# A change to a kernel

A Trainium2 kernel in raw Bass. Each change is traced through the code before it is run; then its result is given, and at the end why.

## The inputs

From the reference program:

~~~python
D_MODEL = 1024
BATCH = 1
SEQ = 256
DEPTH = 2
HEAD_DIM = 64
NA_HEADS = 8
DIFF_HEADS = 4
GQA_Q_HEADS = 8
GQA_KV_HEADS = 2
BRANCH_WIDTH = 512
N_BRANCHES = 3
D_FF = 2816
GRID_W = 64
NA_WIN_ROWS = 8
NA_WIN_COLS = 16
WINDOW = 128
BLOCK = 128
T5_BUCKETS = 32
T5_MAX_DIST = 128
T5_HEADS = DIFF_HEADS + GQA_Q_HEADS
NEG_INF = -1e30
EPS = 1e-6
PROJ_SPLITS = (
    NA_HEADS * HEAD_DIM, NA_HEADS * HEAD_DIM, NA_HEADS * HEAD_DIM,
    DIFF_HEADS * 2 * HEAD_DIM, DIFF_HEADS * 2 * HEAD_DIM, DIFF_HEADS * 2 * HEAD_DIM,
    GQA_Q_HEADS * HEAD_DIM, GQA_KV_HEADS * HEAD_DIM, GQA_KV_HEADS * HEAD_DIM,
)
W_IN_COLS = sum(PROJ_SPLITS)
PROJ_OFFSETS = tuple(sum(PROJ_SPLITS[:i + 1]) for i in range(len(PROJ_SPLITS) - 1))
DEPTH_2 = 1
CTX_LEN = 256
ATTN_HEADS = 8
ATTN_KV_HEADS = 2
GQA_GROUP = ATTN_HEADS // ATTN_KV_HEADS
RET_HEADS = 4
RET_QK_DIM = 64
RET_V_DIM = 128
ATTN_WIDTH = ATTN_HEADS * HEAD_DIM
RET_WIDTH = RET_HEADS * RET_V_DIM
PROJ_DIM = sum(PROJ_SIZES)
def setup_inputs(seed=0):
    out = dict(first_inputs(seed))
    for name, value in second_inputs(seed + 1).items():
        if name != "x":
            out[name + "_2"] = value
    return out
def setup_inputs(seed=0):
    import zlib
    import numpy as np
    out = dict(_drawn_inputs(seed))
    spreads = {}
    factors = {'b_gate': 8.0,
     'na_rpb': 3.671,
     'diff_subln_g': 3.543,
     'gqa_sink': 8.0,
     'b_ada_2': 5.007,
     'norm1_g_2': 3.627,
     'attn_q_norm_2': 8.0,
     'attn_k_norm_2': 8.0,
     'ret_gn_g_2': 5.542,
     'ret_gn_b_2': 8.0,
     'norm2_g_2': 3.077,
     'moe_b_grp_2': 8.0,
     'moe_b_exp_2': 7.673}
    for name, (base, spread) in spreads.items():
        noise = np.random.default_rng([zlib.crc32(name.encode()), seed]).standard_normal(out[name].shape)
        drawn = base * np.exp(spread * noise) if base else spread * noise
        out[name] = jnp.asarray(drawn.astype(out[name].dtype))
    for name, factor in factors.items():
        out[name] = (out[name] * factor).astype(out[name].dtype)
    return out
~~~

## The kernel

This version passes the check below. Parts that the changes do not touch are left out, as marked.

~~~python
import math
from contextlib import ExitStack
import numpy as np
import concourse.bass as bass
from concourse import mybir
ALU = mybir.AluOpType
ACT = mybir.ActivationFunctionType
F32 = mybir.dt.float32
FR = mybir.dt.float32r
U32 = mybir.dt.uint32
I32 = mybir.dt.int32
AX = mybir.AxisListType
P = 128
T = 256
TT = T // P
D = 1024
KD = D // P
DEPTH = 2
FF_BLOCKS = 2816 // 256
BR = 3
HD = 64
NA_H, DIFF_H, GQA_H = 8, 4, 8
NEG = -1e30
EPS = 1e-6
NA_ROWS = 7
NA_RUN = 5 * P + 64
EXPERTS, GROUPS, PER_GROUP = 32, 4, 8
TOP_K = 2
# ... lines 29 to 35 stand in the diff
PAIRS = 4
MOE_PAIRS = 8
DOWN = 7
AHEAD = 0
FAR_AHEAD = 8
PIECE = 1024
WORK = 4
# ... lines 43 to 49 left out
CONST_N = _at
CONST_KEPT = CONST_N - 512
CONST_MOE = CONST_N
# ... lines 53 to 59 left out
def constants():
# ... lines 61 to 72 left out
    row, col = (t // 64).astype(np.float32), (t % 64).astype(np.float32)
# ... lines 74 to 92 left out
    first = np.array([8, 12, 16, 23, 32, 46, 64, 91])
# ... lines 94 to 102 left out
def stream_plan():
    plan = []
# ... lines 105 to 148 left out
    def step(self, k=1):
        self.n += k
        return self.n - 1
def build(nc, I, out):
    ctx = ExitStack()
    with ctx:
        def sb(name, shape, dt=F32):
            return ctx.enter_context(nc.sbuf_tensor(name, shape, dt))
        def ev(name):
            return ctx.enter_context(nc.semaphore(name))
        ps = ctx.enter_context(nc.psum_tensor("ps", [P, 8, 512], F32))
        W = sb("W", [P, RAW, PIECE])
        WH = sb("WH", [P, PAIRS, PIECE], FR)
        WL = sb("WL", [P, PAIRS, PIECE], FR)
        xT = sb("xT", [P, KD, T])
        with nc.sbuf_tensor("mT_split", [P, 2, PIECE], FR) as mT_split:
            pass
        mT = sb("mT", [P, KD, T])
        rs = sb("rs", [P, T])
        rstd = sb("rstd", [P, T])
        C = sb("C", [P, CONST_KEPT])
        ones = sb("ones", [P, P])
        vec = sb("vec", [P, 256])
        eps = sb("eps", [P, 1])
# ... lines 173 to 187 left out
        MOD = sb("MOD", [P, 48, 2])
# ... lines 189 to 195 left out
        rt = sb("rt", [P, 16, 32])
# ... lines 197 to 202 left out
        expert_of = sb("expert_of", [1, 64], I32)
        moe_const = sb("moe_const", [P, 2 * P])
        hl = sb("hl", [P, KD, T], FR)
        def zone(*wanted):
            with ExitStack() as place_of:
                return [place_of.enter_context(nc.sbuf_tensor(*w)) for w in wanted]
# ... lines 209 to 213 left out
        hT = zone(("gap", [P, ZONE // 4], F32), ("hT", [P, KD, T], F32))[1]
        h2h, h2l, XT, Sel, Sel_a, SelW, SelW_a, SelT, hidE, sgE, guE, fold, yS, WD, \
            place, slot, blocks, scan, first, W_extra = zone(
# ... lines 217 to 227 left out
        R = flat(QK[:, :, :]).rearrange("p (h n) -> p h n", h=NA_H)
        R5 = flat(QK[:, 0:18, :]).rearrange("p (h n) -> p h n", h=12)
        xtok = flat(hT[:, :, :]).rearrange("p (a n) -> p a n", a=TT)
        ctok = flat(yT[:, 0:8, :]).rearrange("p (a n) -> p a n", a=TT)
        otok = flat(mT[:, :, :]).rearrange("p (a n) -> p a n", a=TT)
# ... lines 233 to 247 left out
        def col(name, k=0):
            return vec[:, VEC[name][0] + k:VEC[name][0] + k + 1]
# ... lines 250 to 253 left out
        na_scr = nc.dram_tensor("na_scr", (DEPTH * NA_H * NA_ROWS, P), F32, kind="Internal").ap()
        t5_scr = nc.dram_tensor("t5_scr", (12, 512), F32, kind="Internal").ap()
# ... lines 256 to 258 left out
        cload = ev("ctx_load")
        raw_loaded = [ev(f"raw_loaded{i}") for i in range(RAW)]
        high_ready = ev("high_ready")
        low_ready = ev("low_ready")
        pair_used = ev("pair_used")
        plain_used = ev("plain_used")
# ... lines 265 to 267 left out
        work_ready = ev("work_ready")
        work_free = ev("work_free")
        acc_ready = ev("acc_ready")
        x_tiles = ev("x_tiles")
        sq_ready = ev("squares_ready")
        rms = ev("rms_ready")
        h_ready = ev("normed_ready")
        sg_ready = ev("silu_ready")
        smax = ev("row_max_ready")
        exps = ev("exp_ready")
        p_ready = ev("probs_ready")
        gate_ready = ev("tanh_ready")
# ... lines 280 to 286 stand in the diff
        act_setup = ev("act_setup")
        pad_ready = ev("pad_ready")
        pad_load = ev("pad_load")
        scr = ev("scratch_written")
# ... lines 291 to 297 left out
        moe_load = ev("moe_constants_load")
        table_ready = ev("expert_table_ready")
        sel_ready = ev("selection_ready")
        down_loaded = [ev(f"down_loaded{i}") for i in range(DOWN)]
        down_used = ev("down_used")
# ... lines 303 to 308 stand in the diff
        split_at = [i for i, piece in enumerate(plan) if piece[0] in SPLIT]
# ... lines 310 to 320 stand in the diff
                return WH[:, n % PAIRS, :], WL[:, n % PAIRS, :], n - PAIRS
            i = (n - moe_first) % MOE_PAIRS
            before = n - MOE_PAIRS if n - MOE_PAIRS >= moe_first else moe_first - 1
            if i < PAIRS:
# ... lines 325 to 330 left out
        def piece_source(kind, key, c, half):
            if kind == "ffn_down":
                w = I["ffn_w_down"][key[0], key[1]]
                at = (2 * c + half) * P
                return w[at:at + P, :].rearrange("(k p) n -> p k n", p=P)
            if kind == "w_branch":
                return I["w_branch"][key, c // 4].rearrange("(k p) n -> p k n", p=P)[:, :, (c % 4) * 256:(c % 4 + 1) * 256]
            if kind in ("ffn_gate", "ffn_up"):
                w = I["ffn_w_gate" if kind == "ffn_gate" else "ffn_w_up"][key[0], key[1]]
            elif kind in ("moe_gate", "moe_up"):
                w = I["moe_w_gate_2" if kind == "moe_gate" else "moe_w_up_2"][0, bass.ds(key, 1)]
                return w.rearrange("o (k p) n -> p (o k) n", p=P)[:, 4 * half:4 * half + 4, c * 256:(c + 1) * 256]
            else:
                w = {"w_in": I["w_in"], "w_gate": I["w_gate"], "w_o": I["w_o"], "w_ada": I["w_ada_2"],
                     "w_in2": I["w_in_2"], "w_out2": I["w_out_2"]}[kind][key]
            return w.rearrange("(k p) n -> p k n", p=P)[:, 4 * half:4 * half + 4, c * 256:(c + 1) * 256]
        @block.sync
        def _(sp):
            due = Due()
            sp.dma_start(C[:, :], I["consts"][:, 0:CONST_KEPT]).then_inc(loads, 16)
            sp.dma_start(PT[0:12, 1, :], I["consts"][0:12, CONST_KEPT:CONST_N]).then_inc(loads, 16)
            sp.dma_start(xtok, I["x"][0].rearrange("(a p) n -> p a n", p=P)).then_inc(xload, 16)
            def rows(tile, at, n, src):
                sp.dma_start(vrow[at:at + n, tile, :], src).then_inc(loads, 16)
# ... lines 355 to 358 left out
            for half in range(2):
                sp.dma_start(vrow[106:107, 0, half * 64:half * 64 + 64], I["attn_q_norm_2"]).then_inc(loads, 16)
                sp.dma_start(vrow[107:108, 0, half * 64:half * 64 + 64], I["attn_k_norm_2"]).then_inc(loads, 16)
# ... lines 362 to 368 left out
            rows(1, 92, 4, I["ret_gn_b_2"].rearrange("o (k p) -> (o k) p", p=P))
            sp.dma_start(table[:, :], I["rel_bias_table"]).then_inc(loads, 16)
            def spread(dst, src, n):
                row = bass.AP(tensor=src.tensor, offset=0, ap=[[0, P], [1, n]])
                sp.dma_start(dst, row).then_inc(loads, 16)
            spread(sink[:, :], I["gqa_sink"], 16)
            spread(lamrow, I["diff_lambda"], 512)
            spread(dec[:, 0:4], I["ret_decay_fwd_2"], 4)
            spread(dec[:, 4:8], I["ret_decay_bwd_2"], 4)
            spread(rb[:, 0:4], I["moe_b_grp_2"], 4)
# ... lines 379 to 410 stand in the diff
                sp.dma_start(out[0, tt * P:(tt + 1) * P, q * 512:(q + 1) * 512],
                                        otok[:, tt, q * 512:(q + 1) * 512]).then_inc(stored, 16)
            sp.wait_ge(stored, due(stored, 64))
        @block.tensor
        def _(pe):
            due = Due()
            turns = Turns()
            st = {"taken": 0, "pairs": 0, "plain": 0, "down": 0}
            def mm(o, lhsT, rhs, start, stop, then=None, **kw):
                ins = nc.tensor.matmul(o, lhsT, rhs, start=start, stop=stop, skip_group_check=True, **kw)
                if then is not None:
                    ins.then_inc(then, 1)
                elif st["pairs"]:
                    ins.then_inc(pair_used, st["pairs"])
                    st["pairs"] = 0
                elif st["plain"]:
                    ins.then_inc(plain_used, st["plain"])
                    st["plain"] = 0
                elif st["down"]:
                    ins.then_inc(down_used, st["down"])
                    st["down"] = 0
                return ins
# ... lines 433 to 436 left out
            def begin():
                if turns.n >= WORK:
                    pe.wait_ge(work_free, turns.n - WORK + 1)
                return ps[:, turns.bank(), :]
            def dve_did(n):
                pe.wait_ge(work_free, n + 1)
            def take(kind):
                i = st["taken"]
                assert plan[i][0] == kind, (plan[i], kind)
                st["taken"] += 1
                if i in split_no:
                    n = split_no[i]
                    pe.wait_ge(low_ready, n + 1)
                    return split_place(n)[0:2]
                pe.wait_ge(raw_loaded[i % RAW], 16 * (i // RAW + 1))
                return W[:, i % RAW, :]
            def done_pair(n=1):
                st["pairs"] += n
# ... lines 455 to 460 left out
            def norm():
                bank = begin()
                for k in range(KD):
                    if k % 2 == 0:
                        pe.wait_ge(sq_ready, due(sq_ready))
                    mm(bank[:, 0:T], ones[:, :], mT[:, k, :], k == 0, k == KD - 1,
                       then=work_ready if k == KD - 1 else None)
                turns.step()
# ... lines 469 to 479 left out
            def ffn():
                for b in range(FF_BLOCKS + 1):
# ... lines 482 to 486 left out
                    if b:
                        c = b - 1
                        pe.wait_ge(hid_ready, due(hid_ready))
                        for f in range(2):
                            w = take("ffn_down")
                            hid = at((hid_h[:, c % 2, :], hid_l[:, c % 2, :]), f * T, T)
                            for n in range(KD):
                                end = c == FF_BLOCKS - 1 and f == 1
# ... lines 495 to 518 left out
            for l in range(DEPTH):
# ... lines 520 to 529 left out
                for h in range(NA_H):
                    bank = begin()
                    src = R[:, h, 0:640].rearrange("p (a n) -> p a n", n=P)[:, :, 0:64]
# ... lines 533 to 536 left out
                for c in range(15):
# ... lines 538 to 540 left out
                    else:
                        for half in range(2):
                            w = take("w_in")
                            for j in range(4):
                                k = 4 * half + j
                                end = k == KD - 1
# ... lines 547 to 557 left out
                for s in range(36):
                    if s < 24:
# ... lines 560 to 578 left out
                        for f in range(2):
                            for j in range(4):
                                last = i % 2 == 1 and j == 3
# ... lines 582 to 679 left out
            def product(ws, src, bank, g, got):
                for half, w in enumerate(ws):
                    for j in range(4):
                        k = 4 * half + j
                        end = k == KD - 1
# ... lines 685 to 724 left out
            for s in range(18):
# ... lines 726 to 753 left out
                if 0 <= u < 16:
                    h, q = u // 2, u % 2
                    ob = (h % 2) * 64
# ... lines 757 to 787 left out
            pe.wait_ge(h_ready, due(h_ready, KD))
            bank = begin()
            for tt in range(TT):
                for k in range(KD):
                    last = tt == TT - 1 and k == KD - 1
# ... lines 793 to 802 left out
            pe.wait_ge(moe_load, 16)
# ... lines 804 to 814 left out
            def gather(pair):
                pe.wait_ge(sel_ready, due(sel_ready))
                for g in range(4):
                    bank = begin()
                    for j in range(4):
                        k = 2 * g + j // 2
                        for tt in range(TT):
                            part = h2l if j % 2 else h2h
                            mm(bank[:, j * P:(j + 1) * P], part[:, tt, k * P:(k + 1) * P], Sel[:, pair % 2, tt, :],
                               j + tt == 0, tt == 1, then=work_ready if j == 3 and tt else None)
                    last = turns.step()
                return last
            def turn_selection(pair):
                bank = begin()
                for tt in range(TT):
                    ins = nc.tensor.transpose(bank[:, tt * P:(tt + 1) * P], SelW[:, pair % 2, tt, :], ident)
                ins.then_inc(work_ready, 1)
                return turns.step()
            def scatter(pair, ready):
# ... lines 834 to 902 stand in the diff
            due = Due()
            turns = Turns()
            st = {"split": 0, "used": 0}
            def look():
                act.wait_ge(work_ready, turns.n + 1)
                return ps[:, turns.bank(), :]
            def halves(ahead=AHEAD):
                while may_split(st["split"], st["used"], ahead):
                    n = st["split"]
                    i = split_at[n]
                    act.wait_ge(raw_loaded[i % RAW], 16 * (i // RAW + 1))
                    high, _, before = split_place(n)
                    if before >= 0:
                        act.wait_ge(pair_used, before + 1)
                    nc.scalar.activation(high, W[:, i % RAW, :], ACT.Copy).then_inc(high_ready, 1)
                    st["split"] += 1
# ... lines 919 to 929 stand in the diff
                for k in range(KD):
                    act.wait_ge(norm_f, due(norm_f))
                    nc.scalar.activation(hh[:, k, :], mT[:, k, :], ACT.Copy).then_inc(norm_h, 1)
            def ffn():
                for b in range(FF_BLOCKS):
                    used(2)
                    bank = look()
                    nc.scalar.activation(sg[:, b % 2, :], bank, ACT.Silu).then_inc(sg_ready, 1)
# ... lines 938 to 943 left out
            def load_na_bias(l):
                for half in range(2):
                    first = (l * NA_H * NA_ROWS + half) * P
                    src = bass.AP(tensor=na_scr.tensor, offset=first, ap=[[1, 64], [NA_ROWS * P, NA_H], [1, NA_RUN]])
                    act.dma_start(R[half * 64:half * 64 + 64, :, :], src).then_inc(r_load, 16)
            act.wait_ge(pad_ready, due(pad_ready))
            for l in range(DEPTH):
                for h in range(NA_H):
                    at = (l * NA_H + h) * NA_ROWS
                    act.dma_start(padt[at:at + NA_ROWS, 48:79], I["na_rpb"][l, h, 4:11, :]).then_inc(pad_load, 16)
# ... lines 954 to 963 left out
            nc.scalar.activation(sc_[:, :, 1], cols("c_ctx"), ACT.Silu).then_inc(act_setup, 1)
# ... lines 965 to 969 left out
            src = bass.AP(tensor=t5_scr.tensor, offset=0, ap=[[1, P], [512, 12], [1, 3 * P]])
            act.dma_start(R5, src).then_inc(r_load, 16)
# ... lines 972 to 1042 left out
            def side(kind, piece):
                if kind == "ss":
                    n = 512 if piece in (0, 1) else 256
                    bank = look()
                    nc.scalar.activation(PT[:, piece % 2, 0:n], bank[:, 0:n], ACT.Sqrt, bias=eps[:, :],
                                                 scale=1.0 / HD).then_inc(rms, 1)
# ... lines 1049 to 1085 left out
            for j in range(2):
                act.wait_ge(work_free, turns.n - 1 + j)
                nc.scalar.activation(mT[:, 4 + 2 * j:6 + 2 * j, :], mT[:, 2 * j:2 * j + 2, :], ACT.Square).then_inc(sq_ready, 1)
            for j in range(2):
                bank = look()
                nc.scalar.activation(S[:, j, :], bank[:, 0:512], ACT.Sqrt, bias=eps[:, :], scale=1.0 / P).then_inc(rms, 1)
# ... lines 1092 to 1094 left out
            for tt in range(TT):
                act.wait_ge(route_a, due(route_a))
                nc.scalar.activation(rt[:, 8 * tt + 6, 0:4], LG[:, tt, 0:4], ACT.Exp, bias=rt[:, 8 * tt + 1, 0:1],
                                     accum_out=rt[:, 8 * tt + 2, 0:1])
                nc.scalar.activation(rt[:, 8 * tt + 2, 1:2], rt[:, 8 * tt + 5, 1:2], ACT.Exp,
                                                 bias=rt[:, 8 * tt + 1, 1:2]).then_inc(route_e, 1)
            for j in range(4):
                bank = look()
                at = slice((j % 2) * 512, (j % 2 + 1) * 512)
# ... lines 1104 to 1123 stand in the diff
            turns = Turns()
            st = {"split": 0, "used": 0}
            v = nc.vector
            def take():
                dve.wait_ge(work_ready, turns.n + 1)
                return ps[:, turns.bank(), :]
            def give(ins):
                ins.then_inc(work_free, 1)
                return turns.step()
            def given():
                dve.wait_ge(work_free, turns.n)
            def link(ins):
                ins.then_inc(order, 1)
                dve.wait_ge(order, due(order))
            def rests(ahead=AHEAD):
                while may_split(st["split"], st["used"], ahead):
                    n = st["split"]
                    i = split_at[n]
                    dve.wait_ge(high_ready, n + 1)
                    high, low, _ = split_place(n)
                    v.tensor_tensor(low, W[:, i % RAW, :], high.bitcast(F32), ALU.subtract).then_inc(low_ready, 1)
                    st["split"] += 1
            def used(n):
                st["used"] += n
                rests()
            def split_norm(gain):
                take()
                dve.wait_ge(rms, due(rms))
                give(v.reciprocal(rstd[:, :], rs[:, :]))
                given()
                for k in range(KD + 1):
                    if k < KD:
                        v.scalar_tensor_tensor(out=mT[:, k, :], in0=xT[:, k, :], scalar=gain(k), in1=rstd[:, :],
                                               op0=ALU.mult, op1=ALU.mult).then_inc(norm_f, 1)
                    if k:
# ... lines 1159 to 1169 stand in the diff
                    if shift is None:
                        if not pairs:
                            ins.then_inc(h_ready, 1)
                        elif k % 2 == 1:
                            ins.then_inc(x_tiles, 1)
                if shift is not None:
# ... lines 1176 to 1183 stand in the diff
                        v.scalar_tensor_tensor(out=x2, in0=ps[:, b, :], scalar=scale, in1=x2,
                                                           op0=ALU.mult, op1=ALU.add).then_inc(x_tiles, 1)
                    else:
                        for f in range(2):
                            k = 2 * b + f
                            ins = v.scalar_tensor_tensor(out=xT[:, k, :], in0=ps[:, b, f * T:(f + 1) * T],
                                                         scalar=scale(k), in1=xT[:, k, :],
                                                         op0=ALU.mult, op1=ALU.add)
                        ins.then_inc(x_tiles, 1)
            def ffn():
                for b in range(FF_BLOCKS):
                    used(2)
                    take()
                    dve.wait_ge(sg_ready, due(sg_ready))
# ... lines 1198 to 1203 left out
                    v.tensor_tensor(hid_l[:, b % 2, :], hid_f[:, b % 2, :], hid_h[:, b % 2, :].bitcast(F32),
                                    ALU.subtract).then_inc(hid_ready, 1)
# ... lines 1206 to 1209 left out
            v.memset(eps[:, :], EPS).then_inc(pad_ready, 1)
            v.memset(LG[:, :, :], -3e38)
            v.memset(ones[:, :], 1.0).then_inc(setup, 1)
# ... lines 1213 to 1235 left out
            for l in range(DEPTH):
                scale = 1.0 - (0.8 - 0.6 * math.exp(-0.3 * l))
# ... lines 1238 to 1249 left out
            for l in range(DEPTH):
# ... lines 1251 to 1263 left out
                for c in range(15):
# ... lines 1265 to 1274 left out
                    else:
                        tile = {0: 0, 1: 2, 2: 4, 3: 6, 6: 8, 7: 10, 8: 12, 9: 14, 12: 16, 13: 18}[c]
                        scale = HD ** -0.5 if c in (0, 1, 6, 7, 12, 13) else 1.0
                        give(v.tensor_scalar(flat(QK[:, tile:tile + 2, :]), bank, scale, None, ALU.mult))
                for s in range(36):
# ... lines 1280 to 1318 left out
                    if 0 <= u < 24 and (u // 8 != 1 or u % 2 == 1):
# ... lines 1320 to 1323 left out
                        else:
                            ob = (i % 2) * 64
# ... lines 1326 to 1451 left out
            for s in range(18):
# ... lines 1453 to 1475 left out
                if 0 <= u < 16:
                    h, q = u // 2, u % 2
                    ob = (h % 2) * 64
# ... lines 1479 to 1508 left out
            for tt in range(TT):
# ... lines 1510 to 1523 left out
                v.tensor_scalar(rt[:, 8 * tt + 1, 1:2], rt[:, 8 * tt + 5, 0:1], -1.0, None, ALU.mult).then_inc(route_a, 1)
# ... lines 1525 to 1565 left out
            upto = scan[:, 1, n:2 * n]
            table_e = yS[0:1, 0:2, :].rearrange("p a n -> p (a n)")[:, 0:BLOCKS * n].rearrange("p (b e) -> p b e", e=n)
            number = slot_no[0:1, 0:BLOCKS].rearrange("p (b e) -> p b e", e=1).to_broadcast([1, BLOCKS, n])
            dve.wait_ge(moe_load, 16)
            link(v.tensor_tensor(table_e, upto[0:1].rearrange("p (b e) -> p b e", b=1).to_broadcast([1, BLOCKS, n]),
# ... lines 1571 to 1578 stand in the diff
                                        op0=ALU.mult, op1=ALU.add))
            for i, (shift, pick) in enumerate(((1.0, ALU.max), (-OFF, ALU.min))):
                link(v.scalar_tensor_tensor(out=slot[:, 1], in0=slot[:, 0], scalar=shift, in1=chosen[:, :, :],
                                            op0=ALU.add, op1=ALU.mult))
                link(v.tensor_reduce(token_slot[:, :, i], slot[:, 1], AX.X, pick))
# ... lines 1584 to 1588 left out
            def select(pair):
                b = pair % 2
                link(v.tensor_scalar(near[:, :, :], token_slot[:, :, :], float(-2 * SLOTS * pair), None, ALU.add))
                for tt in range(TT):
                    v.tensor_scalar(Sel_a[:, tt, :], slot_no, near[:, tt, 0:1], None, ALU.is_equal)
                    v.tensor_scalar(SelW_a[:, tt, :], slot_no, near[:, tt, 0:1], token_weight[:, tt, 0:1],
                                    ALU.is_equal, ALU.mult)
                    ins = v.tensor_scalar(SelW[:, b, tt, :], slot_no, near[:, tt, 1:2], token_weight[:, tt, 1:2],
                                          ALU.is_equal, ALU.mult)
                link(ins)
                for tt in range(TT):
                    v.scalar_tensor_tensor(out=Sel[:, b, tt, :], in0=slot_no, scalar=near[:, tt, 1:2],
                                           in1=Sel_a[:, tt, :], op0=ALU.is_equal, op1=ALU.add)
                v.tensor_tensor(SelW[:, b], SelW[:, b], SelW_a[:, :, :], ALU.add).then_inc(sel_ready, 1)
            def gathered(pair):
                for g in range(4):
                    bank = take().rearrange("p (m e n) -> p m e n", m=4, e=2)
                    for e in range(2):
                        dst = XT[:, pair % 2, e, g * 4 * SLOTS:(g + 1) * 4 * SLOTS].rearrange("p (m n) -> p m n", m=4)
                        ins = v.tensor_copy(dst, bank[:, :, e, :])
                    give(ins)
# ... lines 1610 to 1647 stand in the diff
_NAMES = ["x", "w_in", "w_branch", "w_gate", "b_gate", "w_o", "norm_g", "final_g", "ffn_w_gate", "ffn_w_up",
          "ffn_w_down", "na_rpb", "diff_lambda", "diff_subln_g", "gqa_sink", "rel_bias_table", "c_2", "ctx_2",
          "c_ctx_2", "w_ada_2", "b_ada_2", "norm1_g_2", "w_in_2", "attn_q_norm_2", "attn_k_norm_2",
          "ret_decay_fwd_2", "ret_decay_bwd_2", "ret_gn_g_2", "ret_gn_b_2", "w_out_2", "norm2_g_2", "moe_w_grp_2",
          "moe_b_grp_2", "moe_w_exp_2", "moe_b_exp_2", "moe_w_gate_2", "moe_w_up_2", "moe_w_down_2",
# ... lines 1653 to 1667 left out
~~~

## The check

Each version is built for the chip and then run in the instruction-level simulator with its race detector on. The run must end, and the outputs must be finite and agree with the reference within bounds. A version can fail by a data race, a semaphore race, a deadlock, NaN or inf, wrong values, a read of memory that it has not written, or a refusal by the build. The simulator fills memory that was never written with NaN and refuses most reads of bytes that still belong to an earlier tile. The race detector takes semaphore waits and drains, with what follows from them, as order. Queue order serves between TensorE's matmuls and transposes, except in the row-tile case below; on another engine it does not order a compute instruction's write after an earlier compute instruction's read, whatever the distance. It also counts as data races, when nothing orders them, two engines on one PSUM bank and 32-partition quadrant, reads included; two matmuls from different row tiles of one tiling mode into one bank and quadrant; and two Pool instructions in which different Q7 cores both read or both write the same 16 partitions, the cores being counted from each operand's start partition. A wait on an engine's compute instruction covers its earlier compute instructions. Most reads of SBUF or PSUM bytes last written under another tensor's name are refused, padding included.

## Change 1, to the kernel above

~~~diff
--- before.py
+++ after.py
@@ -29,7 +29,7 @@
 HIDDEN = 512 // P
 SLOTS = 64
 BLOCKS = (T * TOP_K + EXPERTS * (SLOTS - 1)) // SLOTS
-PAIRS_OF_BLOCKS = (BLOCKS + 1) // 2
+COMMON = EXPERTS
 OFF = 4096.0
 ZONE = 4 * (2304 + 22 * 256 + 12 * 256 + 16 * 256 + 3072 + 4608 + 2048 + 1024)
 RAW = 6
@@ -280,7 +280,7 @@
         yn_ready = ev("diff_norm_ready")
         m_ready = ev("merged_ready")
         n_ready = ev("head_norm_ready")
-        hid_ready = ev("moe_hidden_ready")
+        hid_ready = ev("hidden_ready")
         order = ev("dve_order")
         aorder = ev("act_order")
         setup = ev("setup_ready")
@@ -303,6 +303,7 @@
         route_a = ev("route_arg")
         route_e = ev("route_exp")
         route = ev("route_ready")
+        last_ready = ev("last_results_ready")
         otile = ev("out_tile_ready")
         stored = ev("out_stored")
         plan = stream_plan()
@@ -310,11 +311,12 @@
         split_no = {i: n for n, i in enumerate(split_at)}
         plain_no = {i: n for n, i in enumerate(i for i in range(len(plan)) if i not in split_no)}
         moe_first = next(n for n, i in enumerate(split_at) if plan[i][0] == "moe_gate")
+        moe_rest = moe_first + 8 * COMMON
         def may_split(n, used, ahead):
             if n >= len(split_at) or n < used:
                 return n < used
             if used > moe_first:
-                return n < used + ahead
+                return n < used + ahead and (n < moe_rest or used > moe_rest)
             return n < used + PAIRS - 1 and split_at[n] - RAW < split_at[max(used - 3, 0)]
         def split_place(n):
             if n < moe_first:
@@ -379,32 +381,38 @@
             spread(rb[:, 4:36], I["moe_b_exp_2"], 32)
             sp.dma_start(WR[:, :, 0:4], I["moe_w_grp_2"][0].rearrange("(k p) n -> p k n", p=P)).then_inc(loads, 16)
             sp.dma_start(WR[:, :, 4:36], I["moe_w_exp_2"][0].rearrange("(k p) n -> p k n", p=P)).then_inc(loads, 16)
-            for i, piece in enumerate(plan):
-                if i >= RAW:
-                    if i - RAW in split_no:
-                        sp.wait_ge(low_ready, split_no[i - RAW] + 1)
-                    else:
-                        sp.wait_ge(plain_used, plain_no[i - RAW] + 1)
-                kind, key, c, half = piece
-                if kind == "moe_gate" and c == 0 and half == 0:
-                    if key == 0:
-                        sp.wait_ge(table_ready, due(table_ready))
-                    expert = sp.value_load(expert_of[0:1, key:key + 1], min_val=0, max_val=EXPERTS - 1)
-                src = piece_source(kind, expert if kind in ("moe_gate", "moe_up") else key, c, half)
-                dst = W[:, i % RAW, :].rearrange("p (k n) -> p k n", k=src.shape[1])
-                sp.dma_start(dst, src).then_inc(raw_loaded[i % RAW], 16)
-                if kind == "moe_up" and c == 1 and half == 1:
-                    w = I["moe_w_down_2"][0, bass.ds(expert, 1)].rearrange("o (k p) n -> p (o k) n", p=P)
-                    for k in range(HIDDEN):
-                        d = key * HIDDEN + k
-                        if d >= DOWN:
-                            sp.wait_ge(down_used, d - DOWN + 1)
-                        sp.dma_start(WD[:, d % DOWN:d % DOWN + 1, :], w[:, k:k + 1, :])\
-                            .then_inc(down_loaded[d % DOWN], 16)
-                if piece == ("w_in2", 0, 0, 0):
-                    sp.dma_start(moe_const[:, :], I["consts"][:, CONST_MOE:]).then_inc(moe_load, 16)
-                if piece == ("w_ada", 0, 4, 0):
-                    sp.dma_start(ctok, I["ctx_2"][0].rearrange("(a p) n -> p a n", p=P)).then_inc(cload, 16)
+            def stream(first, last):
+                for i in range(first, last):
+                    kind, key, c, half = plan[i]
+                    if i >= RAW:
+                        if i - RAW in split_no:
+                            sp.wait_ge(low_ready, split_no[i - RAW] + 1)
+                        else:
+                            sp.wait_ge(plain_used, plain_no[i - RAW] + 1)
+                    if kind == "moe_gate" and c == 0 and half == 0:
+                        expert = sp.value_load(expert_of[0:1, key:key + 1], min_val=0, max_val=EXPERTS - 1)
+                    src = piece_source(kind, expert if kind in ("moe_gate", "moe_up") else key, c, half)
+                    dst = W[:, i % RAW, :].rearrange("p (k n) -> p k n", k=src.shape[1])
+                    sp.dma_start(dst, src).then_inc(raw_loaded[i % RAW], 16)
+                    if kind == "moe_up" and c == 1 and half == 1:
+                        w = I["moe_w_down_2"][0, bass.ds(expert, 1)].rearrange("o (k p) n -> p (o k) n", p=P)
+                        for k in range(HIDDEN):
+                            d = key * HIDDEN + k
+                            if d >= DOWN:
+                                sp.wait_ge(down_used, d - DOWN + 1)
+                            sp.dma_start(WD[:, d % DOWN:d % DOWN + 1, :], w[:, k:k + 1, :])\
+                                .then_inc(down_loaded[d % DOWN], 16)
+                    if plan[i] == ("w_in2", 0, 0, 0):
+                        sp.dma_start(moe_const[:, :], I["consts"][:, CONST_MOE:]).then_inc(moe_load, 16)
+                    if plan[i] == ("w_ada", 0, 4, 0):
+                        sp.dma_start(ctok, I["ctx_2"][0].rearrange("(a p) n -> p a n", p=P)).then_inc(cload, 16)
+            moe_at = plan.index(("moe_gate", 0, 0, 0))
+            rest_at = plan.index(("moe_gate", COMMON, 0, 0))
+            stream(0, moe_at)
+            sp.wait_ge(table_ready, 1)
+            stream(moe_at, rest_at)
+            with sp.If(sp.value_load(expert_of[0:1, 63:64], min_val=0, max_val=BLOCKS) > COMMON):
+                stream(rest_at, len(plan))
             for j in range(4):
                 sp.wait_ge(otile, due(otile))
                 tt, q = j // 2, j % 2
@@ -834,69 +842,76 @@
                 dve_did(ready)
                 rows = rows_of(pair)
                 for n in range(KD):
-                    end = pair == PAIRS_OF_BLOCKS - 1
+                    end = 2 * pair + 2 in (COMMON, BLOCKS, BLOCKS + 1)
                     mm(ps[:, n // 2, (n % 2) * T:(n % 2 + 1) * T], yS[0:rows, pair % 2, n * P:(n + 1) * P],
                        SelT[0:rows, pair % 2, :], pair == 0 and n % 2 == 0, end,
                        then=acc_ready if end and n == KD - 1 else None)
-            x_idx = gather(0)
-            turn_selection(0)
-            for e in range(BLOCKS):
-                p_idx, f_idx = {}, {}
-                for t in range(2):
-                    bank = begin()
-                    if t == 0:
-                        dve_did(x_idx)
-                    for which, kind in enumerate(("moe_gate", "moe_up")):
+            def experts(first, last):
+                x_idx = gather(first // 2)
+                turn_selection(first // 2)
+                for e in range(first, last):
+                    p_idx, f_idx = {}, {}
+                    for t in range(2):
+                        bank = begin()
+                        if t == 0:
+                            dve_did(x_idx)
+                        for which, kind in enumerate(("moe_gate", "moe_up")):
+                            for half in range(2):
+                                w = take(kind)
+                                for j in range(4):
+                                    k = 4 * half + j
+                                    end = k == KD - 1
+                                    slots = XT[:, e // 2 % 2, e % 2, k * P:(k + 1) * P]
+                                    o = bank[:, which * 256:(which + 1) * 256]
+                                    mm(o, slots, w[0][:, j * 256:(j + 1) * 256], which + half + j == 0, False)
+                                    mm(o, slots, w[1][:, j * 256:(j + 1) * 256], False, end,
+                                       then=work_ready if which and end else None)
+                                done_pair()
+                        p_idx[t] = turns.step()
+                    for t in range(2):
+                        bank = begin()
+                        dve_did(p_idx[t])
+                        for c in range(4):
+                            mm(bank[:, c * SLOTS:(c + 1) * SLOTS], guE[:, t, c * P:(c + 1) * P], fold[:, :],
+                               c == 0, c == 3, then=work_ready if c == 3 else None)
+                        f_idx[t] = turns.step()
+                    if e > first and e % 2 == 0:
+                        scatter(e // 2 - 1, d_idx)
+                    if e % 2 == 1 and e + 1 < last:
+                        x_idx = gather(e // 2 + 1)
+                        turn_selection(e // 2 + 1)
+                    bank = [begin(), None]
+                    d_idx = turns.step()
+                    bank[1] = begin()
+                    d_idx = turns.step()
+                    ob = (e % 2) * SLOTS
+                    for k in range(HIDDEN):
+                        if k % 2 == 0:
+                            dve_did(f_idx[k // 2])
+                        d = e * HIDDEN + k
+                        pe.wait_ge(down_loaded[d % DOWN], 16 * (d // DOWN + 1))
                         for half in range(2):
-                            w = take(kind)
-                            for j in range(4):
-                                k = 4 * half + j
-                                end = k == KD - 1
-                                slots = XT[:, e // 2 % 2, e % 2, k * P:(k + 1) * P]
-                                o = bank[:, which * 256:(which + 1) * 256]
-                                mm(o, slots, w[0][:, j * 256:(j + 1) * 256], which + half + j == 0, False)
-                                mm(o, slots, w[1][:, j * 256:(j + 1) * 256], False, end,
-                                   then=work_ready if which and end else None)
-                            done_pair()
-                    p_idx[t] = turns.step()
-                for t in range(2):
-                    bank = begin()
-                    dve_did(p_idx[t])
-                    for c in range(4):
-                        mm(bank[:, c * SLOTS:(c + 1) * SLOTS], guE[:, t, c * P:(c + 1) * P], fold[:, :],
-                           c == 0, c == 3, then=work_ready if c == 3 else None)
-                    f_idx[t] = turns.step()
-                if e and e % 2 == 0:
-                    scatter(e // 2 - 1, d_idx)
-                if e % 2 == 1 and e + 1 < BLOCKS:
-                    x_idx = gather(e // 2 + 1)
-                    turn_selection(e // 2 + 1)
-                bank = [begin(), None]
-                d_idx = turns.step()
-                bank[1] = begin()
-                d_idx = turns.step()
-                ob = (e % 2) * SLOTS
-                for k in range(HIDDEN):
-                    if k % 2 == 0:
-                        dve_did(f_idx[k // 2])
-                    d = e * HIDDEN + k
-                    pe.wait_ge(down_loaded[d % DOWN], 16 * (d // DOWN + 1))
-                    for half in range(2):
-                        mm(bank[half][ob:ob + SLOTS, :], hidE[:, e % 2, k * SLOTS:(k + 1) * SLOTS],
-                           WD[:, d % DOWN, half * 512:(half + 1) * 512], k == 0, k == HIDDEN - 1,
-                           then=work_ready if k == HIDDEN - 1 else None)
-                    st["down"] += 1
-            scatter(PAIRS_OF_BLOCKS - 1, d_idx)
-            norm()
+                            mm(bank[half][ob:ob + SLOTS, :], hidE[:, e % 2, k * SLOTS:(k + 1) * SLOTS],
+                               WD[:, d % DOWN, half * 512:(half + 1) * 512], k == 0, k == HIDDEN - 1,
+                               then=work_ready if k == HIDDEN - 1 else None)
+                        st["down"] += 1
+                scatter((last - 1) // 2, d_idx)
+            experts(0, COMMON)
+            pe.wait_ge(table_ready, 1)
+            with pe.If(pe.value_load(expert_of[0:1, 63:64], min_val=0, max_val=BLOCKS) > COMMON):
+                experts(COMMON, BLOCKS)
+            for k in range(KD):
+                if k % 2 == 0:
+                    pe.wait_ge(sq_ready, due(sq_ready))
+                mm(ps[:, WORK, 0:T], ones[:, :], mT[:, k, :], k == 0, k == KD - 1,
+                   then=last_ready if k == KD - 1 else None)
+            pe.wait_ge(h_ready, due(h_ready, KD))
             for j in range(4):
                 tt, q = j // 2, j % 2
-                if j == 0:
-                    pe.wait_ge(h_ready, due(h_ready, KD))
-                bank = begin()
+                bank = ps[:, WORK + (j + 1) % WORK, :]
                 for f in range(4):
                     ins = nc.tensor.transpose(bank[:, f * P:(f + 1) * P], hT[:, 4 * q + f, tt * P:(tt + 1) * P], ident)
-                ins.then_inc(work_ready, 1)
-                turns.step()
+                ins.then_inc(last_ready, 1)
             assert st["taken"] == len(plan)
         @block.scalar
         def _(act):
@@ -919,11 +934,15 @@
             def used(n):
                 st["used"] += n
                 halves()
-            def norm(src, split=False):
+            def norm(src, last=False):
                 for b in range(4):
                     act.wait_ge(x_tiles, due(x_tiles))
                     nc.scalar.activation(mT[:, 2 * b:2 * b + 2, :], src[:, 2 * b:2 * b + 2, :], ACT.Square).then_inc(sq_ready, 1)
-                bank = look()
+                if last:
+                    act.wait_ge(last_ready, 1)
+                    bank = ps[:, WORK, :]
+                else:
+                    bank = look()
                 nc.scalar.activation(rs[:, :], bank[:, 0:T], ACT.Sqrt, bias=eps[:, :], scale=1.0 / D).then_inc(rms, 1)
                 turns.step()
             def round_norm():
@@ -1104,20 +1123,25 @@
                 nc.scalar.activation(h2h[:, j // 2, at], bank, ACT.Copy).then_inc(norm_h, 1)
                 turns.step()
             turns.step()
-            turns.step(5)
-            for e in range(BLOCKS):
-                for t in range(2):
-                    used(4)
-                    turns.step()
-                for t in range(2):
-                    bank = look()
-                    nc.scalar.activation(sgE[:, t, :], bank[:, 0:2 * SLOTS], ACT.Silu).then_inc(sg_ready, 1)
-                    turns.step()
-                if e % 2 == 1 and e + 1 < BLOCKS:
-                    turns.step(5)
-                halves(FAR_AHEAD)
-                turns.step(2)
-            norm(xT)
+            def experts(first, last):
+                turns.step(5)
+                for e in range(first, last):
+                    for t in range(2):
+                        used(4)
+                        turns.step()
+                    for t in range(2):
+                        bank = look()
+                        nc.scalar.activation(sgE[:, t, :], bank[:, 0:2 * SLOTS], ACT.Silu).then_inc(sg_ready, 1)
+                        turns.step()
+                    if e % 2 == 1 and e + 1 < last:
+                        turns.step(5)
+                    halves(FAR_AHEAD)
+                    turns.step(2)
+            experts(0, COMMON)
+            act.wait_ge(table_ready, 1)
+            with act.If(act.value_load(expert_of[0:1, 63:64], min_val=0, max_val=BLOCKS) > COMMON):
+                experts(COMMON, BLOCKS)
+            norm(xT, last=True)
         @block.vector
         def _(dve):
             due = Due()
@@ -1159,11 +1183,15 @@
                         dve.wait_ge(norm_h, due(norm_h))
                         v.tensor_tensor(hl[:, k - 1, :], mT[:, k - 1, :], hh[:, k - 1, :].bitcast(F32),
                                         ALU.subtract).then_inc(h_ready, 1)
-            def norm(src, dst, gain, shift=None, pairs=False):
-                take()
-                dve.wait_ge(rms, due(rms))
-                give(v.reciprocal(rstd[:, :], rs[:, :]))
-                given()
+            def norm(src, dst, gain, shift=None, pairs=False, last=False):
+                if last:
+                    dve.wait_ge(rms, due(rms))
+                    link(v.reciprocal(rstd[:, :], rs[:, :]))
+                else:
+                    take()
+                    dve.wait_ge(rms, due(rms))
+                    give(v.reciprocal(rstd[:, :], rs[:, :]))
+                    given()
                 for k in range(KD):
                     ins = v.scalar_tensor_tensor(out=dst[:, k, :], in0=src[:, k, :], scalar=gain(k), in1=rstd[:, :],
                                                  op0=ALU.mult, op1=ALU.mult)
@@ -1176,8 +1204,9 @@
                     link(ins)
                     for k in range(KD):
                         v.tensor_scalar(dst[:, k, :], dst[:, k, :], shift(k), None, ALU.add).then_inc(h_ready, 1)
-            def residual(scale):
-                dve.wait_ge(acc_ready, due(acc_ready))
+            def residual(scale, waited=False):
+                if not waited:
+                    dve.wait_ge(acc_ready, due(acc_ready))
                 for b in range(4):
                     x2 = flat(xT[:, 2 * b:2 * b + 2, :])
                     if scale is None or isinstance(scale, float):
@@ -1571,8 +1600,9 @@
                                  number, ALU.is_le))
             block_row = rt[0:1, 3:5, :].rearrange("p a n -> p (a n)")[:, 0:BLOCKS]
             link(v.tensor_reduce(block_row, table_e, AX.X, ALU.add))
-            v.tensor_scalar(expert_of[:, 0:BLOCKS], block_row, float(EXPERTS - 1), None, ALU.min)\
-                .then_inc(table_ready, 1)
+            v.tensor_copy(expert_of[:, 63:64], upto[0:1, n - 1:n])
+            link(v.tensor_scalar(expert_of[:, 0:BLOCKS], block_row, float(EXPERTS - 1), None, ALU.min))
+            v.tensor_copy(rt[:, 3, 0:1], eps[:, :]).then_inc(table_ready, 1)
             link(v.tensor_tensor(first[:, :], upto, blocks[:, :], ALU.subtract))
             begins = first[:, :].rearrange("p (a e) -> p a e", a=1).to_broadcast([P, TT, n])
             link(v.scalar_tensor_tensor(out=slot[:, 0], in0=begins, scalar=float(SLOTS), in1=place[:, :, :],
@@ -1610,38 +1640,41 @@
             def selection_turned(pair):
                 bank = take()
                 give(v.tensor_copy(SelT[:, pair % 2, :], bank[:, 0:T]))
-            select(0)
-            gathered(0)
-            selection_turned(0)
-            for e in range(BLOCKS):
-                if e % 2 == 1 and e + 1 < BLOCKS:
-                    select(e // 2 + 1)
-                for t in range(2):
-                    used(4)
-                    bank = take()
-                    give(v.tensor_copy(guE[:, t, :], bank))
-                for t in range(2):
-                    bank = take()
-                    dve.wait_ge(sg_ready, due(sg_ready))
-                    give(v.tensor_tensor(hidE[:, e % 2, t * P:(t + 1) * P], sgE[:, t, :], bank[:, P:2 * P],
-                                         ALU.mult))
-                if e % 2 == 1 and e + 1 < BLOCKS:
-                    gathered(e // 2 + 1)
-                    selection_turned(e // 2 + 1)
-                rests(FAR_AHEAD)
-                for half in range(2):
-                    bank = take()
-                    ob = (e % 2) * SLOTS
-                    give(v.tensor_copy(yS[ob:ob + SLOTS, e // 2 % 2, half * 512:(half + 1) * 512],
-                                       bank[ob:ob + SLOTS, :]))
-            residual(lambda k: MOD[:, 40 + k, 0:1])
-            norm(xT, hT, lambda k: col("final2", k))
+            def experts(first, last):
+                select(first // 2)
+                gathered(first // 2)
+                selection_turned(first // 2)
+                for e in range(first, last):
+                    if e % 2 == 1 and e + 1 < last:
+                        select(e // 2 + 1)
+                    for t in range(2):
+                        used(4)
+                        bank = take()
+                        give(v.tensor_copy(guE[:, t, :], bank))
+                    for t in range(2):
+                        bank = take()
+                        dve.wait_ge(sg_ready, due(sg_ready))
+                        give(v.tensor_tensor(hidE[:, e % 2, t * P:(t + 1) * P], sgE[:, t, :], bank[:, P:2 * P],
+                                             ALU.mult))
+                    if e % 2 == 1 and e + 1 < last:
+                        gathered(e // 2 + 1)
+                        selection_turned(e // 2 + 1)
+                    rests(FAR_AHEAD)
+                    for half in range(2):
+                        bank = take()
+                        ob = (e % 2) * SLOTS
+                        give(v.tensor_copy(yS[ob:ob + SLOTS, e // 2 % 2, half * 512:(half + 1) * 512],
+                                           bank[ob:ob + SLOTS, :]))
+                dve.wait_ge(acc_ready, due(acc_ready))
+            experts(0, COMMON)
+            with dve.If(dve.value_load(expert_of[0:1, 63:64], min_val=0, max_val=BLOCKS) > COMMON):
+                experts(COMMON, BLOCKS)
+            residual(lambda k: MOD[:, 40 + k, 0:1], waited=True)
+            norm(xT, hT, lambda k: col("final2", k), last=True)
             for j in range(4):
                 tt, q = j // 2, j % 2
-                bank = take()
-                give(v.tensor_copy(otok[:, tt, q * 512:(q + 1) * 512], bank))
-                given()
-                v.tensor_copy(rt[:, 3, 0:1], eps[:, :]).then_inc(otile, 1)
+                dve.wait_ge(last_ready, j + 2)
+                v.tensor_copy(otok[:, tt, q * 512:(q + 1) * 512], ps[:, WORK + (j + 1) % WORK, :]).then_inc(otile, 1)
         @block.gpsimd
         def _(pool):
             pass
~~~

### Trace

1. The hunks in order.
 - `PAIRS_OF_BLOCKS` goes, `COMMON = EXPERTS` comes. `hid_ready` gets another label, and semaphore `last_ready` is added.
 - `moe_rest` limits `may_split`.
 - SP: the piece loop becomes `stream(first, last)`, called for a common part and, under `sp.If`, a rest. `table_ready` is waited for as literal 1.
 - PE: `experts(first, last)`, the second call under `pe.If`. The final norm and transposes use `ps[:, WORK ...]` and `last_ready`.
 - ACT: `experts` likewise, and `norm(last=True)`.
 - DVE: `norm(last=True)` uses `link`, `residual` may skip its wait, `expert_of[:, 63:64]` is written, `table_ready` moves to a later copy, `experts` goes under `dve.If`, and output copies signal `otile` directly.

2. Constants. `BLOCKS = (256*2 + 32*63)//64 = 2528//64 = 39`, and `COMMON = 32`. The first call runs blocks 0..31 (pairs 0..15), the second blocks 32..38 (pairs 16..19). The condition on each engine is `expert_of[63] > 32`.

3. Who writes `expert_of[63]`? `v.tensor_copy(expert_of[:, 63:64], upto[0:1, n - 1:n])` stores the last prefix count, which appears to be the number of blocks in use. The following `link(...)` waits for a later DVE instruction, which covers it, so DVE's own `value_load` is ordered. For SP, PE and ACT the signal is on `v.tensor_copy(rt[:, 3, 0:1], ...).then_inc(table_ready, 1)`, later still, and each waits for `table_ready` to reach 1. That copy overwrites part of `block_row`, whose reader was the linked `tensor_scalar`; the link closes it. Column 63 does not overlap columns 0..38.

4. Splitting limits. Each block has 8 split pieces, so `moe_rest = moe_first + 256`. At e=0, `used(4)` sets used to moe_first+4 and pieces below it are split. At e=15, after both calls, used is moe_first+128 and `halves(8)` runs up to moe_first+136. At e=31, used equals moe_rest; `n < moe_rest or used > moe_rest` stops at n = moe_rest, so no engine waits for a piece whose load is conditional. In the rest, the first `used(4)` gives used > moe_rest and splitting resumes. ACT and DVE use the same function, hence agree.

5. Loads. `stream(moe_at, rest_at)` waits at i for `low_ready` of piece i-6, or for `plain_used` where that piece is not split, always in the common part or earlier. The slot counts `16 * (i // RAW + 1)` are by index, and the rest is contiguous with the common part. Down pieces: d = 4e+k, up to 127 in the common part; `down_used` needs at most 127-7+1 = 121. PE's deferred `st["down"]` is emitted by the next `mm` without `then`, the last being in `scatter(15)`. Nothing pending crosses the branch.

6. Accumulator completion. `end = 2 * pair + 2 in (32, 39, 40)` is true at pair 15 and pair 19. `acc_ready` is therefore raised once per call, and each DVE `experts` ends with `dve.wait_ge(acc_ready, due(acc_ready))`. With the branch skipped, `residual(..., waited=True)` does not ask for the second increment.

7. Which way does the branch go? There are 512 assignments, and blocks in use are the sum over experts of ceil(n_e/64). Exceeding 32 with 32 experts requires nearly all experts in use and several just above multiples of 64. For an even spread of 16 tokens each, the count is exactly 32. The factors on `moe_b_grp_2` and `moe_b_exp_2` (8.0 and 7.673) enlarge the routing biases, which skews the load; an expert left unused removes a block. A count of at most 32 is by far the likelier, and the printed lines do not fix it further. The branch is then skipped on all engines, so every counter kept while the program is being written out and waited for after the branch must survive a skipped body.

8. Some of the counters at the skipped bodies, one by one.
 - `turns` / `work_ready` / `work_free`: after the branch, PE, ACT and DVE use fixed banks and `last_ready`. ACT's `turns.step()` in `norm` is harmless.
 - `sg_ready`, `sel_ready`, `down_loaded`: not waited for after the branch.
 - `sq_ready`, `x_tiles`, `rms`, `h_ready`, `otile`: not touched in `experts`.
 - `order`: `select(pair)` runs `link(...)` twice, and `link` is `ins.then_inc(order, 1)` followed by `dve.wait_ge(order, due(order))`.

9. Is `order` waited for after the branch? `norm(xT, hT, ..., last=True)` contains `link(v.reciprocal(rstd[:, :], rs[:, :]))`. The second call's selects are: `select(16)` at entry, then at e = 33, 35, 37 (e+1 = 34, 36, 38, all below 39), so `select(17)`, `select(18)`, `select(19)`. That is 4 selects and 8 links. With N increments before the branch, the written program has `due(order)` at N+8 when the norm is reached, so the link there waits for N+9.

10. At run time with the branch skipped, `order` stands at N. The reciprocal raises it to N+1, and DVE waits for N+9. No other printed engine raises `order`, and DVE itself is the one waiting. The body of `Due` is left out, but its uses (`due(stored, 64)`, `due(h_ready, KD)`) show a running total of expected increments per semaphore. No printed line restores the total after the `If`.

11. Consequences: DVE never issues the final scaling, so `h_ready` is not raised, PE waits at `pe.wait_ge(h_ready, due(h_ready, KD))`, no `last_ready` of 2 arrives, and SP waits for `otile`. The run stops.

12. Is something met earlier? PSUM at the end: `ps[:, 4]` is written by PE after `sq_ready`, itself after ACT's squares of the residual results, after DVE's last bank reads. Bank 4's last transpose follows `h_ready`, after ACT's read through `rms`. Banks 5, 6 and 7 are free by then too. The order closes these. `otok` shares a place with `mT`; PE's reads of `mT` precede `last_ready` 1, and ACT's wait for that precedes `rms`. This closes too.

13. Pair state in the common part: `x_idx`, `gather`, `turn_selection` step 4+1 turns, matching ACT's `turns.step(5)` and DVE's 4 gives plus 1. At e=31, `e + 1 < last` is false on all three. No mismatch precedes the hang.

14. Weighing. The fault ranked first is the `order` total advanced by 8 in a skipped body, then waited for by the reciprocal's link. It holds on every schedule in which the count is at most 32, which the routing sizes make very likely. Only a count above 32 would let the wait be met. The forecast is a hang in the final norm.

Verdict before the run: it deadlocks (chance of passing: 7 in 100).

### Result

The version deadlocked.

~~~text
DeadlockException: Deadlock detected!
simulate(): machine quiescent with 49 timeline(s) still parked — deadlock:
  core 0 I-20305: parked on SemWait { wait: SyncWait { sync_type: semaphore, id: 122, ant_name: Some("normed_ready"), wait_mode: sem_ge_imm, wait_value: Some(80), wait_reg: None }, receive_overhead_ns: 29 }
  core 0 I-28148: parked on SemWait { wait: SyncWait { sync_type: semaphore, id: 132, ant_name: Some("dve_order"), wait_mode: sem_ge_imm, wait_value: Some(310), wait_re
~~~

## Trying a fix

Steps 9 and 10 found it: the parked `dve_order` wait for 310 is their N+9, so N is 301 and, with the branch skipped, the reciprocal raises it only to 302. `normed_ready` at 80 is PE's wait behind it. One repair is an order count that no skipped body advances; `last_order` supplies it.

~~~diff
--- before.py
+++ after.py
@@ -305,4 +305,5 @@
         route = ev("route_ready")
         last_ready = ev("last_results_ready")
+        last_order = ev("last_norm_order")
         otile = ev("out_tile_ready")
         stored = ev("out_stored")
@@ -1187,5 +1188,6 @@
                 if last:
                     dve.wait_ge(rms, due(rms))
-                    link(v.reciprocal(rstd[:, :], rs[:, :]))
+                    v.reciprocal(rstd[:, :], rs[:, :]).then_inc(last_order, 1)
+                    dve.wait_ge(last_order, 1)
                 else:
                     take()
~~~

`last_order` is raised once, by the reciprocal, and waited for at 1 whether or not the branch runs. The wait still covers earlier DVE work before `rstd` is read and `hT` written. One more semaphore is used. The remaining risk is a fault hidden behind the hang, in the reused PSUM banks or the direct `otile` signals; both close when recounted, so a pass is likely. Chance of passing: 88 in 100.

The patched version passed the check.

The pass confirms that the reciprocal's count was the fault and that nothing behind it fails the check; the patched version was not run on a chip. The patch cures the fault and gives up no part of the change, at the cost of one semaphore. The skipped branch itself leaves `order` at N, 301, and the reciprocal then makes it 302. Both numbers rest on `Due`, whose body is left out, and neither is printed; giving "normed_ready" to PE is likewise a reading.

## Why change 1 failed

The deciding rule is that a wait after a runtime `If` must be met whichever way the branch goes, so its value may not count increments from a body that can be skipped, unless the path that skips it makes them up. The rule comes from the code, with `Due` read from its uses, and the runs bear it out. A chip would hang as well (not run): the Trainium skill's page on debugging hangs names unsatisfiable semaphore waits. Before the change no printed body was conditional.

The trace in hindsight. The forecast was right, and by the real cause. Steps 9 and 10 decided it, and the patched version passed with only the reciprocal's count moved.

Step 7 is false in "several just above multiples of 64": with all 32 experts in use, one expert holding 65 assignments and the other 31 sharing 447, at most 64 each, already gives 33 blocks. Its lean to 32 or fewer was a guess about the data, which the result bears out. Step 10 rested on the left-out body of `Due`; the printed wait for 310 fits its reading.

To carry over. When a body moves under a runtime `If`, list every semaphore whose expected total is counted while the program is written, helpers such as `link` included, and check that each wait after the branch can be met when the body is skipped.
